# A change to a kernel

A Trainium2 kernel in raw Bass. Each change is traced through the code before it is run; then its result is given, and at the end why.

## The inputs

From the reference program:

~~~python
D_MODEL = 1024
BATCH = 1
SEQ = 512
DEPTH = 2
CHUNK = 64
MEM_LEN = 256
SGU_BLOCK = 128
A_GROUPS = 4
A_WIDTH = D_MODEL // 2
A_GROUP_DIM = A_WIDTH // A_GROUPS
POOL_WINDOWS = (2, 4, 8, 16)
B_WIDTH = D_MODEL // 2
B_GROUP_DIM = B_WIDTH // len(POOL_WINDOWS)
C_WIDTH = D_MODEL
CONV_K = 3
XATTN_HEADS = 4
XATTN_HEAD_DIM = D_MODEL // XATTN_HEADS
D_FF = ((8 * D_MODEL // 3 + 127) // 128) * 128
FFN_CONV_K = 3
LN_EPS = 1e-5
DEEPNORM_ALPHA = (2 * DEPTH) ** 0.25
DEEPNORM_BETA = (8 * DEPTH) ** -0.25
N_EVEN = (DEPTH + 1) // 2
N_ODD = DEPTH // 2
DEPTH_2 = 1
HEAD_DIM = 64
D_RWKV = 512
D_ATT = 512
D_MIX = D_RWKV + D_ATT
N_RWKV_HEADS = D_RWKV // HEAD_DIM
N_ATT_HEADS = D_ATT // HEAD_DIM
LORA_W = 64
LORA_A = 64
N_LEFT_CHUNKS = 8
BAND = (N_LEFT_CHUNKS + 1) * CHUNK
REL_CLIP = 128
N_REL = CHUNK + REL_CLIP
RMS_EPS = 1e-6
GN_EPS = 64e-5
D_SHIFT = 4 * D_RWKV + LORA_W + LORA_A
D_IN = D_SHIFT + 4 * D_ATT
_drawn_inputs = setup_inputs
def setup_inputs(seed=0):
    out = dict(first_inputs(seed))
    for name, value in second_inputs(seed + 1).items():
        if name != "x":
            out[name + "_2"] = value
    return out
def setup_inputs(seed=0):
    import zlib
    import numpy as np
    out = dict(_drawn_inputs(seed))
    spreads = {}
    factors = {'sgu_ln_g': 7.416,
     'sgu_ln_b': 8.0,
     'sgu_b': 2.964,
     'ffn_conv_b': 8.0,
     'b_ada_2': 4.616,
     'w2_2': 5.457,
     'k_k_2': 39.01,
     'k_a_2': 6.187,
     'lnx_g_2': 4.535,
     'lnx_b_2': 26.996,
     'q_norm_g_2': 8.0,
     'k_norm_g_2': 8.0,
     'rel_bias_2': 6.832}
    for name, (base, spread) in spreads.items():
        noise = np.random.default_rng([zlib.crc32(name.encode()), seed]).standard_normal(out[name].shape)
        drawn = base * np.exp(spread * noise) if base else spread * noise
        out[name] = jnp.asarray(drawn.astype(out[name].dtype))
    for name, factor in factors.items():
        out[name] = (out[name] * factor).astype(out[name].dtype)
    return out
~~~

## The kernel

This version passes the check below. Parts that the changes do not touch are left out, as marked.

~~~python
from contextlib import ExitStack
import concourse.bass as bass
from concourse import mybir
F = mybir.dt.float32
FR = mybir.dt.float32r
ALU = mybir.AluOpType
ACT = mybir.ActivationFunctionType
AX = mybir.AxisListType
P = 128
D = 1024
T = 512
DFF = 2816
ALPHA = 4.0 ** 0.25
NR = 4
NH = 5
# ... lines 16 to 29 left out
    def up(self, *names):
        self.n += self.step
        for name in names:
            self.values[name] = self.n
        self.latest[self.engine] = (self.sem, self.n)
        return self.sem, self.step
    def at(self, name):
        return self.sem, 1 if self.counted is None else self.counted[name]
class Banks:
# ... lines 39 to 41 left out
    def take(self, name):
        i = self.idle.pop(0)
        self.former[name], self.holder[i], self.place[name] = self.holder.get(i), name, i
        return self.tiles[i]
    def back(self, *names):
        self.idle += [self.place[name] for name in names]
    def tile(self, name):
        return self.tiles[self.place[name]]
    def vacant(self, name):
        old = self.former[name]
        if old is None or self.counted is None:
            return []
        return [self.counted[old]]
    def empties(self, name, sig, *events):
        got = sig.up(*events)
        self.values[name] = (sig.sem, sig.n)
        return got
def build(nc, I, out):
    with ExitStack() as ctx:
# ... lines 61 to 70 left out
        SCR = sb("SCR", [P, 3136])
        CST = sb("CST", [P, 144])
        VEC = sb("VEC", [P, 384])
        SM = sb("SM", [P, 256])
        with ExitStack() as operands:
            XH, XL = [operands.enter_context(nc.sbuf_tensor(name, [P, 8, T], FR)) for name in ("XH", "XL")]
# ... lines 77 to 88 left out
        d_tok = [nc.dram_tensor(f"token_sums{l}", (11, P, 768), F, kind="Internal").ap() for l in range(2)]
# ... lines 90 to 95 left out
        for engines in (None, nc):
            latest, sigs = {}, {}
            def sig(name, engine, step=1):
                if name not in sigs:
                    sigs[name] = Sig(semaphore(name), step, engine, latest, counted and counted[0][name])
                return sigs[name]
# ... lines 102 to 115 left out
def programs(nc, I, out, sig, ps, latest, XR, XH, XL, RAW, WH, WL, VH, VL, MH, ML, GB, BIG, BIGR, LATE, LATER, LAST, SCR, SCRR, CST,
# ... lines 117 to 123 left out
    def big(off, n, a=None):
        v = BIG[:, off:off + n]
        return v if a is None else v.rearrange("p (a b) -> p a b", a=a)
# ... lines 127 to 131 left out
    vcol, rows_of = {}, {}
    for name, n in VEC_ROWS:
        vcol[name] = sum(k for _, k in VEC_ROWS[:len(vcol)])
    def vec(name, j=0):
        return VEC[:, vcol[name] + j:vcol[name] + j + 1]
    chunks, first = [], {}
    def w_cols(w, k0, pieces):
        v = w[k0:k0 + 256, :].rearrange("(k p) n -> p k n", p=P)
        at, got = 0, []
# ... lines 141 to 143 left out
        chunks.append((got, at, None))
    def w_block(stage, w, c0, n=512, rows=1024):
        first[stage] = len(chunks)
        for k in range(0, rows, 256):
            w_cols(w, k, [(c0, n)])
    def w_columns(stage, w, c0, n, wide=128):
        first[stage] = len(chunks)
        for c in range(c0, c0 + n, wide):
            for r in range(0, 1024, 131072 // wide):
                chunks.append(([(None, wide, w[r:r + 131072 // wide, c:c + wide].rearrange("(k p) n -> p k n", p=P))], 512, None))
    def w_keys(l, *parts):
        for n in parts:
            w_columns(("kvk", l, n), I["xa_wkv"][l], 128 * n, 128)
    def w_values(l, *parts):
# ... lines 158 to 164 stand in the diff
        first["ffn", l] = len(chunks)
        w = I["ffn_w_down"][l]
        for name, k in FAST:
            if name == "a":
                chunks.append(([((0, 1), 512, w[128 * k:128 * k + 128, 0:512].unsqueeze(1)),
# ... lines 170 to 178 stand in the diff
    w_keys(0, 0, 1, 2, 3, 4, 5, 6)
    for l in range(2):
        if l == 0:
            for b, c0 in enumerate((512, 1024, 0)):
# ... lines 183 to 187 left out
        else:
            w_keys(1, 2)
            for b, c0 in enumerate((1024, 2048, 1536, 2560, 0, 512)):
# ... lines 191 to 222 left out
    n_in2, n_out2 = first["in2", "k"], first["out2", 0]
# ... lines 224 to 234 left out
    w_hi, w_lo = sig("w_hi", "A"), sig("w_lo", "V")
    gemm, turn = sig("gemm", "PE"), sig("turn", "PE")
    x_hi, x_lo = sig("x_hi", "A"), sig("x_lo", "V")
    cst_in, vec_in = sig("cst_in", "dma", 16), sig("vec_in", "dma", 16)
    mem_in = [sig(f"mem_in{q}", "dma", 16) for q in range(2)]
    x_in = [sig(f"x_in{t}", "dma", 16) for t in range(4)]
    gb_in, mixw_in = sig("gb_in", "dma", 16), sig("mixw_in", "dma", 16)
    rel_in, rel_out, early_in = [sig(n, "dma", 16) for n in ("rel_in", "rel_out", "early_in")]
    ada_in = [sig(f"ada_in{i}", "dma", 16) for i in range(4)]
    kv_out = sig("kv_out", "A")
    start_v = sig("start_v", "V")
    ln_v, ln_g = sig("ln_v", "V"), sig("ln_g", "G")
    mix_pe, mix_a, mix_v, mix_g = sig("mix_pe", "PE"), sig("mix_a", "A"), sig("mix_v", "V"), sig("mix_g", "G")
    xa_pe, xa_a, xa_v = sig("xa_pe", "PE"), sig("xa_a", "A"), sig("xa_v", "V")
    ffn_a, ffn_v = sig("ffn_a", "A"), sig("ffn_v", "V")
# ... lines 250 to 256 stand in the diff
        while made["hi"] < min(n, n_chunks):
            i = made["hi"]
            w = chunks[i][1]
            e.wait_ge(*w_in[raw_of[i]].at(i))
            if before(half_of, i) is not None:
                e.wait_ge(*gemm.at(("used", before(half_of, i))))
            if half_of[i] > 2 and i >= n_out2:
                e.wait_ge(*x_lo.at(("y2", 7)))
            e.activation(halves_of(i)[0][:, :, 0:w], raw(i)[:, :, 0:w], ACT.Copy).then_inc(*w_hi.up(i))
            made["hi"] += 1
    def lo_to(e, n):
        while made["lo"] < min(n, n_chunks):
            i = made["lo"]
            w = chunks[i][1]
            wh, wl = halves_of(i)
            e.wait_ge(*w_hi.at(i))
            e.tensor_tensor(wl[:, :, 0:w], raw(i)[:, :, 0:w], wh[:, :, 0:w].bitcast(F),
                            ALU.subtract).then_inc(*w_lo.up(i))
            made["lo"] += 1
    def load_to(e, n):
        while made["w"] < min(n, n_chunks):
            i = made["w"]
            if before(raw_of, i) is not None:
                e.wait_ge(*w_lo.at(before(raw_of, i)))
# ... lines 281 to 297 left out
    def gemm_t(e, stage, nm, ntok=T, side=None, ready=None, order=(0, 1, 2, 3)):
        i0 = first[stage]
        bs = [ps.take((stage, m)) for m in range(nm)]
        for c in range(4):
            i = i0 + c
            wh, wl = halves_of(i)
            e.wait_ge(*w_lo.at(i))
            for m in range(nm):
# ... lines 306 to 308 left out
                for k in range(2):
                    kt = 2 * c + k
                    if ready and m == 0:
                        e.wait_ge(*ready(kt))
# ... lines 313 to 315 left out
                    if kt == 7:
                        r.then_inc(*gemm.up((stage, m), *[("used", i)] * (m == nm - 1)))
                    elif m == nm - 1 and k == 1:
                        r.then_inc(*gemm.up(("used", i)))
# ... lines 320 to 324 left out
    def gemm_c(e, stage, nm, side=None, per=2, each=iter(())):
        for m in range(nm):
# ... lines 327 to 329 left out
            e.wait_ge(*w_lo.at(i))
            for w in ps.vacant((stage, m)):
                e.wait_ge(*w)
            for kt in range(8):
                r = mm3(e, b[:, :], wh[:, kt, :], wl[:, kt, :], XH[:, kt, :], XL[:, kt, :], kt == 0, kt == 7)
                if kt == 7:
                    r.then_inc(*gemm.up((stage, m), ("used", i)))
# ... lines 337 to 340 left out
    def keys_pe(e, l, *parts, ready=None):
        for n in parts:
# ... lines 343 to 345 left out
            e.wait_ge(*w_lo.at(i))
            for w in ps.vacant(("kvk", l, n)):
                e.wait_ge(*w)
            for kt in range(8):
                if ready:
                    e.wait_ge(*ready(kt))
                r = mm3(e, b[:, 0:256], wh[:, kt, :], wl[:, kt, :], MH[:, kt, :], ML[:, kt, :], kt == 0, kt == 7)
            r.then_inc(*gemm.up(("kvk", l, n), ("used", i)))
            ps.back(("kvk", l, n))
    def values_pe(e, l, n):
        bs = [ps.take(("kvv", l, n, t)) for t in range(2)]
        for c in range(2):
            i = first["kvv", l, n] + c
            wh, wl = [columns(w, 256) for w in halves_of(i)]
            e.wait_ge(*w_lo.at(i))
            for t in range(2):
# ... lines 362 to 368 left out
                if c:
                    r.then_inc(*gemm.up(("kvv", l, n, t), *[("used", i)] * t))
                elif t:
                    r.then_inc(*gemm.up(("used", i)))
# ... lines 373 to 385 left out
    def gemm_late(e, stage, nm, turned, order=(0, 1, 2, 3), fill=None):
        i0 = first[stage]
        bs = [ps.take((stage, m)) for m in range(nm)]
        for half in range(2):
            if half and fill:
                fill()
            e.wait_ge(*x_lo.at((turned, 2 * half + 1, 1)))
            cs = slice(256 * half, 256 * half + 256)
            for c in range(4):
                i = i0 + c
                wh, wl = halves_of(i)
                if half == 0:
                    e.wait_ge(*w_lo.at(i))
                for m in range(nm):
# ... lines 400 to 402 left out
                    for k in range(2):
# ... lines 404 to 407 left out
                        if half and kt == 7:
                            r.then_inc(*gemm.up((stage, m), *[("used", i)] * (m == nm - 1)))
                        elif half and m == nm - 1 and k == 1:
                            r.then_inc(*gemm.up(("used", i)))
                if half == 0 and c in (0, 2):
                    t = 2 + c // 2
                    e.wait_ge(*ln_v.at((turned, t)))
                    turn_pe(e, turned, t)
        ps.back(*[(stage, m) for m in order])
    def gemm_n(e, stage, xs, nc4, nt=4, final=None, ready=None, side=None):
        i0 = first[stage]
        bs = [ps.take((stage, t)) for t in range(nt)]
        cut = nc4 - 4 if final else nc4
        def part(c, t):
            i = i0 + c
            wh, wl = halves_of(i)
            if t == 0:
                e.wait_ge(*w_lo.at(i))
            if c == 0:
                for w in ps.vacant((stage, t)):
                    e.wait_ge(*w)
            for k in range(2):
                kt = 2 * c + k
                if ready and t == 0:
                    e.wait_ge(*ready(kt))
                xh, xl = xs(kt, t)
                r = mm3(e, bs[t][:, :], xh, xl, wh[:, k, :], wl[:, k, :], kt == 0, kt == 2 * nc4 - 1)
            if c == nc4 - 1:
                r.then_inc(*gemm.up((stage, t), *[("used", i)] * (t == nt - 1)))
            elif t == nt - 1:
                r.then_inc(*gemm.up(("used", i)))
# ... lines 439 to 467 left out
    def turn_dve(e, n, t, hi=XH, lo=XL, halves=(0, 1)):
        for q in halves:
            e.wait_ge(*x_hi.at((n, t, q)))
            e.tensor_tensor(lo[:, 4 * q:4 * q + 4, 128 * t:128 * t + 128], k4(ps.tile((n, t, q))[:, :]),
                            hi[:, 4 * q:4 * q + 4, 128 * t:128 * t + 128].bitcast(F),
                            ALU.subtract).then_inc(*ps.empties((n, t, q), x_lo, (n, t, q)))
# ... lines 474 to 484 left out
        keys_pe(e, 0, 0, ready=lambda kt: x_lo.at(("mem", 1, kt // 4)))
# ... lines 486 to 523 left out
    def start_dve(e):
# ... lines 525 to 538 left out
        e.tensor_copy(VEC[:, :], ps.tile("vec")[:, 0:384]).then_inc(*ps.empties("vec", start_v, "vec"))
        e.wait_ge(*c_a.at("tanh"))
        e.tensor_scalar(ca, ca, 0.5, 0.5, ALU.mult, ALU.add).then_inc(*start_v.up("half"))
        e.wait_ge(*start_v.at("half"))
# ... lines 543 to 546 left out
    def vec_rows():
        def wide(v):
            return v.rearrange("a (m c) -> (a m) c", c=P)
        at = {
            "fcw0": I["ffn_conv_w"][0].rearrange("k (m c) -> (k m) c", c=P),
            "fcw1": I["ffn_conv_w"][1].rearrange("k (m c) -> (k m) c", c=P),
            "ccw": I["c_conv_w"][0].rearrange("k (m c) -> (k m) c", c=P),
            "fcb0": wide(I["ffn_conv_b"][0:1]), "fcb1": wide(I["ffn_conv_b"][1:2]),
            "rk": I["r_k_2"][0].rearrange("(a b) c -> a (b c)", b=2),
# ... lines 556 to 560 left out
        got = []
# ... lines 562 to 574 left out
    def load_gb(e, name, g, b):
        e.dma_start(GB[:, 0:D], g.partition_broadcast(P)).then_inc(*gb_in.up())
        e.dma_start(GB[:, 1024:1024 + D], b.partition_broadcast(P)).then_inc(*gb_in.up(name))
# ... lines 578 to 595 left out
    def norm_g_dve(e, x, n, t, nstat, g, loaded):
        e.wait_ge(*latest["V"])
        e.bn_aggr(mv[:, t, :], stats[:, t, 0:nstat, :]).then_inc(*ln_v.up((n, t, "aggr")))
        e.wait_ge(*ln_v.at((n, t, "aggr")))
        e.wait_ge(*loaded)
        e.scalar_tensor_tensor(out=x, in0=x, scalar=mv[:, t, 0:1], in1=g, op0=ALU.subtract,
                               op1=ALU.mult).then_inc(*ln_v.up((n, t, "g")))
    def norm_b_dve(e, x, n, t, b):
        e.wait_ge(*ln_v.at((n, t, "g")))
        e.wait_ge(*ln_g.at((n, t)))
        e.scalar_tensor_tensor(out=x, in0=x, scalar=rs[:, t:t + 1], in1=b, op0=ALU.mult,
                               op1=ALU.add).then_inc(*ln_v.up((n, t)))
    def norm_pool(e, n, t):
        e.wait_ge(*ln_v.at((n, t, "aggr")))
# ... lines 610 to 612 left out
    def ln_in_dve(e, stage, j, t):
        o = XR[:, t, 512 * j:512 * j + 512]
        e.wait_ge(*gemm.at((stage, t)))
        e.scalar_tensor_tensor(out=o, in0=o, scalar=ALPHA, in1=ps.tile((stage, t))[:, :], op0=ALU.mult,
                               op1=ALU.add).then_inc(*ps.empties((stage, t), ln_v, (stage, t, "in")))
        e.wait_ge(*ln_v.at((stage, t, "in")))
        e.bn_stats(stats[:, t, j, :], o).then_inc(*ln_v.up((stage, t, "stats")))
    def out_ln_pe(e, n, ready):
        def behind(t):
            e.wait_ge(*ln_v.at((n, t)))
            turn_pe(e, n, t)
# ... lines 624 to 628 left out
    def rows_ln_act(e, n, i):
        turn_act(e, n, 0)
        hi_to(e, i + 1 + NH)
        turn_act(e, n, 1)
        hi_to(e, i + 4 + NH)
# ... lines 634 to 815 left out
    def c_dve(e, turned):
        e.wait_ge(*gemm.at(("down", 0, 4, 1)))
# ... lines 818 to 845 left out
        for j in range(8):
            e.wait_ge(*x_hi.at(("c", j)))
            e.tensor_tensor(XL[:, j, :], cv[:, j, :], XH[:, j, :].bitcast(F), ALU.subtract).then_inc(*x_lo.up(("c", j)))
# ... lines 849 to 911 left out
    def cross_act(e, l, turned):
# ... lines 913 to 922 left out
        e.wait_ge(*x_lo.at(("ab" if l == 0 else "c", 7)))
# ... lines 924 to 976 left out
    def cross_dve(e, l, turned):
# ... lines 978 to 1001 left out
        def values(h):
            for d in range(2):
                e.wait_ge(*x_hi.at(("xa", l, 2 * h + d)))
                e.tensor_tensor(XL[:, 2 * h + d, :], ps.tile(("pv", l, h, d))[:, :], XH[:, 2 * h + d, :].bitcast(F),
                                ALU.subtract).then_inc(*ps.empties(("pv", l, h, d), x_lo, ("xa", l, 2 * h + d)))
# ... lines 1007 to 1030 left out
    mod = SM[:, 148:172]
# ... lines 1032 to 1043 left out
    def ada_step_pe(e):
        def step(nb, k):
            if k == 10:
# ... lines 1047 to 1050 left out
                e.wait_ge(*ada_v.at(("acc", nb, 7)))
# ... lines 1052 to 1057 left out
    def ada_step_dve(e):
        def step(nb, k):
            a = 4 * nb + k // 2
            if k == 0:
# ... lines 1062 to 1067 left out
                e.tensor_scalar(acc, ada[a % 4][:, 0, :], ca[:, 0:1], None, ALU.mult).then_inc(*ada_v.up(("acc", nb, 0)))
            elif k < 8:
                e.wait_ge(*ada_in[a % 4].at(a))
                e.wait_ge(*ada_v.at(("acc", nb, k - 1)))
                e.scalar_tensor_tensor(out=acc, in0=ada[a % 4][:, k % 2, :], scalar=ca[:, k:k + 1], in1=acc, op0=ALU.mult,
                                       op1=ALU.add).then_inc(*ada_v.up(("acc", nb, k)))
            elif k == 11:
                e.wait_ge(*ada_pe.at(nb))
                e.tensor_tensor(mod[:, 4 * nb:4 * nb + 4], VEC[:, vcol["ba"] + 4 * nb:vcol["ba"] + 4 * nb + 4],
                                ps.tile(("ada", nb))[:, 0:4], ALU.add).then_inc(*ps.empties(("ada", nb), ada_v, ("mod", nb)))
        return step
    def ada_load(e, a):
# ... lines 1080 to 1082 left out
        else:
            e.wait_ge(*ada_v.at(("acc", (a - 4) // 4, 2 * (a % 4) + 1)))
# ... lines 1085 to 1120 left out
        j, key = 2 * nb + i, (("up", l, nb), 2 + i)
# ... lines 1122 to 1173 left out
        e.scalar_tensor_tensor(out=c, in0=g[:, 0:512], scalar=vec(f"fcw{l}", j), in1=c, op0=ALU.mult,
                               op1=ALU.add).then_inc(*ffn_v.up(("c", l, j)))
    def gated_dve(e, l, nb, i):
        j = 2 * nb + i
        e.wait_ge(*ffn_a.at(("gelu", l, j)))
# ... lines 1179 to 1186 stand in the diff
    def token_place(l):
        return (late(1536, 512), late(2816, 256)) if l == 0 else (late(5120, 512), late(5632, 256))
    def token_sums(e, l, k):
        pair_of, last = token_place(l)
        s3, s2 = pair_of[:, 0:256], pair_of[:, 256:512]
        a11, a21, a12, a22 = hT[:, k, 0:256], hT[:, k, 256:512], hT[:, 11 + k, 0:256], hT[:, 11 + k, 256:512]
        if k:
            e.wait_ge(*tok_out.at((l, k - 1)))
# ... lines 1195 to 1201 left out
        e.tensor_tensor(a21, a21, a22, ALU.subtract).then_inc(*ffn_v.up(("s1", l, k)))
# ... lines 1203 to 1205 left out
        e.tensor_tensor(last, a12, s2, ALU.add).then_inc(*ffn_v.up(("s", l, k)))
    def token_out(e, l, k):
        pair_of, last = token_place(l)
        e.wait_ge(*ffn_v.at(("s", l, k)))
        e.dma_start(d_tok[l][k][:, 0:512], pair_of).then_inc(*tok_out.up())
# ... lines 1211 to 1218 stand in the diff
        else:
# ... lines 1220 to 1236 stand in the diff
        if n < 2:
            if l:
                return [x[:, 2 * n:2 * n + 2, :].rearrange("p a n -> p (a n)") for x in (MH, ML)]
            return [LATER[:, at:at + 512] for at in ((512, 1024), (2304, 3328))[n]]
        if name == "C":
            w = 256 * pair(q)
            return [BIGR[:, 1024 * q + i * w:1024 * q + i * w + w] for i in range(2)]
        s = RINGED.index(n) % 8
        return XH[:, s, :], XL[:, s, :]
    def item_from(n):
        name, k = ITEMS[n]
# ... lines 1248 to 1258 stand in the diff
        if name in "AB":
            return x
        if name in "CD":
            return x[:, 0:256 * pair(k)].rearrange("p (k n) -> p k n", n=256)
        return x.rearrange("p (u k n) -> p k u n", u=2, k=2)[:, 0:pair(k), :, :]
    def item_hi(e, l, n):
        name, k = ITEMS[n]
        if n < 2:
            e.wait_ge(*(gemm.at(("kvv", 1, 3, 1)) if l else xa_pe.at(("pv", 0, 3, 1))))
        elif name == "C":
            for a in range(2 * k, 2 * k + pair(k)):
                e.wait_ge(*x_lo.at(("item", l, ITEMS.index(("A", a)))))
        elif RINGED.index(n) < 8:
            e.wait_ge(*gemm.at((("up", l, 10), 3)))
        else:
            e.wait_ge(*gemm.at(("used", first["ffn", l] + item_last(RINGED[RINGED.index(n) - 8]))))
        if name == "A":
# ... lines 1276 to 1282 stand in the diff
    def item_lo(e, l, n):
        e.wait_ge(*x_hi.at(("item", l, n)))
        hi, lo = item_home(l, n)
        e.tensor_tensor(item_view(n, lo), item_from(n), item_view(n, hi).bitcast(F), ALU.subtract).then_inc(
            *x_lo.up(("item", l, n)))
    def sums_pool(e, l, step):
        w = I["ffn_w_down"][l]
        place = {"t2": 0, "t3": 1, "t1": 2, "t4": 3}
        def part(name, g):
            return d_sum[l][6 * g:6 + 5 * g, :, place[name], :].rearrange("k p n -> p k n")
        def block(r, c, g):
            return w[1408 * r + 768 * g:1408 * r + 768 + 640 * g, 512 * c:512 * c + 512].rearrange("(k p) n -> p k n", p=P)
        def copied(name, g, src):
            e.dma_start(part(name, g), src).then_inc(*sum_in[name][g].up((l, "copy")))
        def added(name, g, src):
            e.wait_ge(*sum_in[name][g].at((l, "copy")))
            e.dma_start(part(name, g), src, accum_op=ALU.add).then_inc(*sum_in[name][g].up(l))
        for g in range(2):
            if step == 0:
                copied("t1", g, block(0, 1, g))
                copied("t3", g, block(0, 1, g))
            if step == 1:
                added("t1", g, block(0, 0, g))
                added("t3", g, block(1, 1, g))
            if step == 2:
                e.wait_ge(*sum_in["t3"][g].at(l))
                copied("t2", g, part("t3", g))
            if step == 3:
                added("t2", g, block(0, 0, g))
            if step == 4:
                e.wait_ge(*sum_in["t2"][g].at(l))
                copied("t4", g, part("t2", g))
            if step == 5:
                added("t4", g, block(1, 0, g))
# ... lines 1317 to 1330 stand in the diff
        if l == 0:
            values_pe(e, 1, 0)
        ps.back((("up", l, 10), 0), (("up", l, 10), 1))
        def operand(m, at):
            hi, lo = item_home(l, m)
            return hi[:, at:at + 128], lo[:, at:at + 128]
        def ready(m):
            e.wait_ge(*x_lo.at(("item", l, m)))
        def product(key, m, at, i, k, start, stop):
            wh, wl = halves_of(i)
            xh, xl = operand(m, at)
            return mm3(e, ps.tile(key)[:, :], xh, xl, wh[:, k, :], wl[:, k, :], start, stop)
        for s, (name, k) in enumerate(ITEMS[0:22]):
            e.wait_ge(*w_lo.at(i0 + s))
            ready(s)
            of = ((1, 0), (5, 256)) if name == "A" else ((6, 256), (7, 0))
            for half, (p, at) in enumerate(of):
                for u in range(2):
                    key = ("down", l, p, u)
                    if k == 0:
                        ps.take(key)
                        for w in ps.vacant(key):
                            e.wait_ge(*w)
                    r = product(key, s, at + 128 * u, i0 + s, half, k == 0, k == 10)
                    names = [key] * (k == 10) + [("used", i0 + s)] * (half and u)
                    if names:
# ... lines 1357 to 1411 stand in the diff
        item_hi(e, l, 4)
        if l == 0:
# ... lines 1414 to 1420 stand in the diff
                    e.activation(U[u], ps.tile(("down", l, 1, u))[:, :], ACT.Copy).then_inc(
                        *ps.empties(("down", l, 1, u), dn_a, ("u", l, u)))
# ... lines 1423 to 1444 stand in the diff
        def x(t, j):
            return XR[:, t, 512 * j:512 * j + 512]
        def stats_of(t, j):
            e.bn_stats(stats[:, t, j, :], x(t, j)).then_inc(*ln_v.up((n, t, j, "stats")))
        def scaled(t, j, src):
            return e.scalar_tensor_tensor(out=x(t, j), in0=x(t, j), scalar=ALPHA, in1=src, op0=ALU.mult, op1=ALU.add)
        def add(p, t, j):
            key = ("down", l, p, t % 2)
            e.tensor_tensor(x(t, j), x(t, j), ps.tile(key)[:, :], ALU.add).then_inc(*ps.empties(key, ln_v, (n, t, j)))
            e.wait_ge(*ln_v.at((n, t, j)))
# ... lines 1455 to 1464 stand in the diff
                stats_of(t, 1)
            else:
                e.wait_ge(*gemm.at(("down", l, 4, u)))
                e.wait_ge(*ln_v.at((n, "x21", u)))
                add(4, t, 0)
                stats_of(t, 0)
            norm_g_dve(e, XR[:, t, :], n, t, 2, GB[:, 0:1024], gb_in.at(n))
        def row_end(t):
# ... lines 1473 to 1479 stand in the diff
                    scaled(u, 0, U[u]).then_inc(*ln_v.up((n, "x11", u)))
                if s == 21:
                    e.wait_ge(*gemm.at(("down", l, 6, u)))
# ... lines 1483 to 1510 stand in the diff
            if s == 5:
# ... lines 1512 to 1541 stand in the diff
    def square_act(e, t):
        e.wait_ge(*ln_v.at((("ffn", 1), t)))
        if t:
            e.wait_ge(*rms_a.at(("sq", t - 1)))
        e.activation(SCR[:, 0:1024], XR[:, t, :], ACT.Square, accum_out=ss[:, t:t + 1]).then_inc(*rms_a.up(("sq", t)))
    def xn_act(e, t):
        e.wait_ge(*rms_g.at(t))
        e.activation(xn[:, t, :], XR[:, t, :], ACT.Copy, scale=rq[:, t:t + 1]).then_inc(*rms_a.up(("xn", t)))
    def rms_pool(e, t):
        e.wait_ge(*rms_a.at(("sq", t)))
        e.tensor_scalar(ss[:, t:t + 1], ss[:, t:t + 1], 1.0 / D, 1e-6, ALU.mult, ALU.add).then_inc(*rms_g.up(("ms", t)))
        e.wait_ge(*rms_g.at(("ms", t)))
# ... lines 1554 to 1559 stand in the diff
        e.dma_start(L[3].rearrange("p (h k) -> p h k", h=8),
                    bass.AP(tensor=d_rel.tensor, offset=0, ap=[[1, 128], [384, 8], [1, 256]])).then_inc(*early_in.up())
        e.dma_start(exch, I["cstd"]).then_inc(*early_in.up("early"))
    B = [big(2048 * i, 2048) for i in range(6)]
# ... lines 1564 to 1568 left out
    h_pe, h_a, h_v = sig("h_pe", "PE"), sig("h_a", "A"), sig("h_v", "V")
    p2_pe, p2_a, p2_v, p2_g = sig("p2_pe", "PE"), sig("p2_a", "A"), sig("p2_v", "V"), sig("p2_g", "G")
    at_pe, at_a, at_v, at_g = sig("at_pe", "PE"), sig("at_a", "A"), sig("at_v", "V"), sig("at_g", "G")
    spx, spg, spb = sig("spill_x", "dma", 16), sig("spill_g", "dma", 16), sig("spill_b", "dma", 16)
# ... lines 1573 to 1607 left out
    def bias_dve(e, m):
        e.wait_ge(*p2_pe.at(("bias", m)))
        e.tensor_copy(VH[3 + m // 2][:, m % 2, :], ps.tile(("bias", m))[:, :]).then_inc(
            *ps.empties(("bias", m), p2_v, ("bias", m)))
    def h_rows_act(e):
        e.dma_start(d_x, XR[:, :, :].rearrange("p a b -> p (a b)")).then_inc(*spx.up("x"))
        e.wait_ge(*rms_v.at("s1"))
        for k in range(8):
            h = hs[k % 4]
            if k % 2:
                e.wait_ge(*h_pe.at(k))
                if k >= 4:
                    e.wait_ge(*x_lo.at(("h2", k - 4)))
                e.activation(h, ps.tile(("h", k))[:, :], ACT.Identity, scale=s1[:, k:k + 1], bias=mod[:, k:k + 1]).then_inc(
# ... lines 1622 to 1626 left out
    def h_rows_dve(e):
        def low(k):
            e.wait_ge(*x_hi.at(("h2", k)))
            e.tensor_tensor(XL[:, k, :], hs[k % 4], XH[:, k, :].bitcast(F), ALU.subtract).then_inc(*x_lo.up(("h2", k)))
        e.wait_ge(*rel_out.at("rel"))
        e.wait_ge(*rms_v.at("s1"))
        e.wait_ge(*rms_a.at(("xn", 3)))
        for k in range(8):
            if k % 2 == 0:
                e.wait_ge(*h_pe.at(k))
                if k >= 4:
                    e.wait_ge(*x_lo.at(("h2", k - 4)))
# ... lines 1639 to 1715 left out
    def att_turns(scores, normed, turned, values):
        ready = []
        for n in range(0, 38, 2):
            for j in ready:
                values(j)
            ready = []
# ... lines 1722 to 1846 left out
        j, key = MU[name] + m, (("in2", name), m)
# ... lines 1848 to 1854 left out
        o, key = HOME[name][m][:, 1:512], (("in2", name), m)
# ... lines 1856 to 1925 left out
        key = (("in2", name), t)
# ... lines 1927 to 1959 left out
    def dense_dve(e, run, norm, late, closing):
        e.tensor_scalar(omu, VEC[:, vcol["mu"]:vcol["mu"] + 17], -1.0, 1.0, ALU.mult, ALU.add).then_inc(*p2_v.up("omu"))
# ... lines 1962 to 2220 left out
    def b3(key, at=0, n=4):
# ... lines 2222 to 2495 left out
    def normed_act(e, t):
        for n in range(8):
# ... lines 2498 to 2500 left out
            if n == 7:
                e.wait_ge(*nm_pe.at(t))
                for m in range(4):
                    o = NV[t][:, 128 * m:128 * m + 128]
                    i = ps.tile(("yt", t))[:, 128 * m:128 * m + 128]
                    got = ps.empties(("yt", t), nm_a, ("yt", t)) if m == 3 else nm_a.up()
                    e.activation(o, i, ACT.Identity, scale=vec("lxg", m), bias=vec("lxb", m)).then_inc(*got)
# ... lines 2508 to 2571 left out
    def closing_dve(e):
        e.wait_ge(*st_pe.at(("y", 7)))
        e.memset(ones, 1.0).then_inc(*o_v.up())
        for n in range(12):
            if n < 2:
                for k in range(4 * n, 4 * n + 4):
                    e.tensor_scalar(dg[:, k, :], ident, mod[:, 16 + k:17 + k], None, ALU.mult).then_inc(*o_v.up(("dg", k)))
# ... lines 2579 to 2593 left out
    def split_dve(e, t):
        e.wait_ge(*x_hi.at(("yr", t)))
        e.tensor_tensor(XL[:, 0:4, 128 * t:128 * t + 128], v4(NV[t]), XH[:, 0:4, 128 * t:128 * t + 128].bitcast(F),
                        ALU.subtract).then_inc(*x_lo.up(("yr", t)))
# ... lines 2598 to 2600 left out
    def half_dve(e, m):
        e.wait_ge(*x_hi.at(("y2", 4 + m)))
        e.tensor_tensor(XL[:, 4 + m, :], sga[m], XH[:, 4 + m, :].bitcast(F), ALU.subtract).then_inc(*x_lo.up(("y2", 4 + m)))
# ... lines 2604 to 2608 left out
        key, cs = (("out2", j), t), slice(512 * j, 512 * j + 512)
# ... lines 2610 to 2697 left out
    def out_part_pe(e, t, c):
# ... lines 2699 to 2701 left out
        if c == 0:
            for w in ps.vacant((("out2", 0), t)):
                e.wait_ge(*w)
            e.wait_ge(*x_lo.at(("yr", t)))
        if c >= 2:
            e.wait_ge(*x_lo.at(("y2", 2 * c + 1)))
        if t == 0:
            e.wait_ge(*w_lo.at(i))
# ... lines 2710 to 2713 left out
        if c == 3:
            r.then_inc(*gemm.up((("out2", 0), t), *[("used", i)] * (t == 3)))
            ps.back((("out2", 0), t))
        elif t == 3:
            r.then_inc(*gemm.up(("used", i)))
# ... lines 2719 to 2746 left out
    def scalar(e):
# ... lines 2748 to 2750 left out
        for l in range(2):
# ... lines 2752 to 2755 left out
            out_ln_act(e, ("xa", l))
            up_act(e, l, ("xa", l))
# ... lines 2758 to 2760 left out
    def gpsimd(e):
        e.memset(one, 1.0).then_inc(*ada_g.up("one"))
        start_pool(e)
        ab_pool(e)
        for l in range(2):
            for name, after, g, b in (("mix", "xa", "ln_xa_g", "ln_xa_b"), ("xa", "ffn", "ln_ffn_g", "ln_ffn_b"),
# ... lines 2767 to 2776 stand in the diff
                    early_pool(e)
                for t in range(4):
                    norm_pool(e, (name, l), t)
                    if (name, l) == ("ffn", 1):
                        rms_pool(e, t)
                k = l + (after == "mix")
                if k < 2:
# ... lines 2784 to 2794 stand in the diff
        start_sync(e)
        load_to(e, first["up", 1, 0] + ahead)
        for a in range(4):
            ada_load(e, a)
        slot = 0
        for nb in range(1, 11):
            for c in range(4):
                for half in range(2):
# ... lines 2803 to 2864 left out
~~~

## The check

Each version is built for the chip and then run in the instruction-level simulator with its race detector on. The run must end, and the outputs must be finite and agree with the reference within bounds. A version can fail by a data race, a semaphore race, a deadlock, NaN or inf, wrong values, a read of memory that it has not written, or a refusal by the build. The simulator fills memory that was never written with NaN and refuses most reads of bytes that still belong to an earlier tile.

## Change 1, to the kernel above

~~~diff
--- before.py
+++ after.py
@@ -158,7 +158,7 @@
         for n in parts:
             w_columns(("kvv", l, n), I["xa_wkv"][l], 1024 + 256 * n, 256, 256)
     FAST = [(name, q + i) for q in range(0, 11, 2) for name in "ab" for i in range(min(2, 11 - q))]
-    FAST += [("c", k) for k in range(11)] + [("e", q) for q in range(6)]
+    FAST += [(name, q) for name in "cde" for q in range(6)]
     def pair(q):
         return min(2, 11 - 2 * q)
     def w_fast(l):
@@ -170,9 +170,10 @@
                                 ((1, 2), 512, d_sum[l][k][:, 2:3, :])], 512, ("t1", l, k)))
             if name == "b":
                 chunks.append(([((0, 2), 512, d_sum[l][k][:, 0:2, :])], 512, ("t3", l, k)))
-            if name == "c":
-                chunks.append(([((0, 2), 512, w[1408 + 128 * k:1536 + 128 * k, :].rearrange("p (k n) -> p k n", k=2))],
-                               512, None))
+            if name in "cd":
+                c = 512 * "cd".index(name)
+                chunks.append(([((0, pair(k)), 512, w[1408 + 256 * k:1408 + 256 * k + 128 * pair(k), c:c + 512].rearrange(
+                    "(k p) n -> p k n", p=P))], 512, None))
             if name == "e":
                 v = d_sum[l][2 * k:2 * k + pair(k)]
                 chunks.append(([((0, pair(k)), 512, v[:, :, 3, :].rearrange("k p n -> p k n"))], 512, ("t4", l, 2 * k + pair(k) - 1)))
@@ -250,7 +251,7 @@
     ada_pe, ada_v, ada_g = sig("ada_pe", "PE"), sig("ada_v", "V"), sig("ada_g", "G")
     c_a = sig("c_act", "A")
     sum_in = {name: [sig(f"sum_{name}{g}", "dma", 16) for g in range(2)] for name in ("t1", "t2", "t3", "t4")}
-    tok_out, tok_in = sig("tok_out", "dma", 16), [sig(f"tok_in{i}", "dma", 16) for i in range(2)]
+    tok_out, tok_in = sig("tok_out", "dma", 16), [sig(f"tok_in{i}", "dma", 16) for i in range(3)]
     dn_a = sig("dn_a", "A")
     made = {"hi": 0, "lo": 0, "w": 0}
     def hi_to(e, n):
@@ -1179,8 +1180,8 @@
         e.tensor_tensor(hT[:, j, :], gc[i], ps.tile((("up", l, nb), i))[:, :], ALU.mult).then_inc(
             *ps.empties((("up", l, nb), i), ffn_v, ("h", l, j)))
     ITEMS = [(name.upper(), k) for name, k in FAST if name in "ab"]
-    ITEMS += [(name, q) for q in range(6) for name in "CD"] + [("E", q) for q in range(6)]
-    ring = [big(11264 + 512 * i, 512) for i in range(2)]
+    ITEMS += [(name, q) for name in "CDE" for q in range(6)]
+    ring = [big(11264, 512), big(11776, 512), SCR[:, 2568:3080]]
     LOADED = [("B", k) for k in range(11)] + [("D", q) for q in range(6)]
     U = [SCR[:, 1028 + 512 * u:1540 + 512 * u] for u in range(2)]
     Y = [SCR[:, 512 * u:512 * u + 512] for u in range(2)]
@@ -1211,8 +1212,8 @@
         e.dma_start(d_tok[l][k][:, 512:768], last).then_inc(*tok_out.up((l, k)))
     def token_in(e, l, i):
         name, k = LOADED[i]
-        if i >= 2:
-            e.wait_ge(*x_lo.at(("item", l, ITEMS.index(LOADED[i - 2]))))
+        if i >= 3:
+            e.wait_ge(*x_lo.at(("item", l, ITEMS.index(LOADED[i - 3]))))
         elif l == 0:
             e.wait_ge(*rel_out.at("rel"))
             e.wait_ge(*xa_pe.at(("pv", 0, 3, 1)))
@@ -1220,17 +1221,14 @@
             e.wait_ge(*xa_pe.at(("pv", 1, 3, 1)))
         if name == "B":
             e.wait_ge(*tok_out.at((l, k)))
-            e.dma_start(ring[i % 2], d_tok[l][k][:, 0:512]).then_inc(*tok_in[i % 2].up((l, i)))
+            e.dma_start(ring[i % 3], d_tok[l][k][:, 0:512]).then_inc(*tok_in[i % 3].up((l, i)))
         else:
             e.wait_ge(*tok_out.at((l, 10)))
-            e.dma_start(ring[i % 2][:, 0:256 * pair(k)].rearrange("p (k n) -> p k n", n=256),
+            e.dma_start(ring[i % 3][:, 0:256 * pair(k)].rearrange("p (k n) -> p k n", n=256),
                         d_tok[l][2 * k:2 * k + pair(k), :, 512:768].rearrange("k p n -> p k n")).then_inc(
-                *tok_in[i % 2].up((l, i)))
+                *tok_in[i % 3].up((l, i)))
     def item_last(n):
-        name, q = ITEMS[n]
-        if name in "AB":
-            return n
-        return 22 + min(2 * q + 1, 10) if name in "CD" else 33 + q
+        return n if n < 22 else {"D": 28, "E": 34}[ITEMS[n][0]] + ITEMS[n][1]
     RINGED = [n for kind in ("AB", "D", "E") for n in range(2, 40) if ITEMS[n][0] in kind]
     def item_home(l, n):
         name, q = ITEMS[n]
@@ -1248,11 +1246,11 @@
         if name == "A":
             return hT[:, k, :]
         if name == "B":
-            return ring[k % 2]
+            return ring[k % 3]
         if name == "C":
             return hT[:, 11 + 2 * k:11 + 2 * k + pair(k), 0:256]
         if name == "D":
-            return ring[(11 + k) % 2][:, 0:256 * pair(k)].rearrange("p (k n) -> p k n", n=256)
+            return ring[(11 + k) % 3][:, 0:256 * pair(k)].rearrange("p (k n) -> p k n", n=256)
         return hT[:, 11 + 2 * k:11 + 2 * k + pair(k), 256:512].rearrange("p k (u n) -> p k u n", u=2)
     def item_view(n, x):
         name, k = ITEMS[n]
@@ -1276,7 +1274,7 @@
             e.wait_ge(*ffn_v.at(("s1", l, k)))
         elif name in "BD":
             i = LOADED.index((name, k))
-            e.wait_ge(*tok_in[i % 2].at((l, i)))
+            e.wait_ge(*tok_in[i % 3].at((l, i)))
         else:
             e.wait_ge(*ffn_v.at(("h", l, 10 + 2 * k + pair(k))))
         e.activation(item_view(n, item_home(l, n)[0]), item_from(n), ACT.Copy).then_inc(*x_hi.up(("item", l, n)))
@@ -1317,14 +1315,14 @@
     def tokens_pool(e, l):
         for k in range(9):
             token_out(e, l, k)
-            if k > 1 and k < 4:
-                token_in(e, l, k - 2)
+            if 2 < k < 6:
+                token_in(e, l, k - 3)
     def down_pool(e, l):
-        for i in range(2, 17):
+        for i in range(3, 17):
             token_in(e, l, i)
-            if i == 3:
+            if i == 6:
                 token_out(e, l, 9)
-            if i == 7:
+            if i == 8:
                 token_out(e, l, 10)
     def down_pe(e, l):
         n, i0 = ("ffn", l), first["ffn", l]
@@ -1357,55 +1355,44 @@
                         r.then_inc(*gemm.up(*names))
             if k == 10:
                 ps.back(*[("down", l, p, u) for p, _ in of for u in range(2)])
-        for k in range(11):
-            i, mc = i0 + 22 + k, 22 + 2 * (k // 2)
-            e.wait_ge(*w_lo.at(i))
-            for half, p in enumerate((2, 3)):
-                if k % 2 == 0:
-                    ready(mc + half)
-                for u in range(2):
-                    key = ("down", l, p, u)
-                    if k == 0:
-                        ps.take(key)
-                        for w in ps.vacant(key):
-                            e.wait_ge(*w)
-                    r = product(key, mc + half, 256 * (k % 2) + 128 * u, i, half, k == 0, k == 10)
-                    names = [key] * (k == 10) + [("used", i)] * (half and u)
-                    if names:
-                        r.then_inc(*gemm.up(*names))
-        ps.back(*[("down", l, p, u) for p in (2, 3) for u in range(2)])
-        def last(q, u):
-            i, m = i0 + 33 + q, 34 + q
+        def part(name, q, u):
+            i, m, key = i0 + FAST.index((name, q)), ITEMS.index((name.upper(), q)), ("down", l, {"c": 2, "d": 3, "e": 4}[name], u)
             if u == 0:
                 e.wait_ge(*w_lo.at(i))
                 ready(m)
+            if q == 0:
+                ps.take(key)
+                for w in ps.vacant(key):
+                    e.wait_ge(*w)
             for k in range(pair(q)):
-                r = product(("down", l, 4, u), m, 256 * u + 128 * k, i, k, (q, k) == (0, 0), (q, k) == (5, 0))
-            names = [("down", l, 4, u)] * (q == 5) + [("used", i)] * u
+                at = 256 * u + 128 * k if name == "e" else 256 * k + 128 * u
+                r = product(key, m, at, i, k, (q, k) == (0, 0), q == 5)
+            names = [key] * (q == 5) + [("used", i)] * u
             if names:
                 r.then_inc(*gemm.up(*names))
         def behind(t):
             if l == 0:
                 e.wait_ge(*ln_v.at((n, t)))
                 turn_pe(e, n, t)
-        for u in range(2):
-            ps.take(("down", l, 4, u))
-            for w in ps.vacant(("down", l, 4, u)):
-                e.wait_ge(*w)
-        for q in range(2):
+        for q in range(6):
             for u in range(2):
-                last(q, u)
-        for u in range(2):
-            for q in range(2, 6):
-                last(q, u)
-                if (u, q) in ((0, 5), (1, 3)):
-                    behind(u)
-        ps.back(*[("down", l, 4, u) for u in range(2)])
+                part("c", q, u)
+        ps.back(("down", l, 2, 0), ("down", l, 2, 1))
+        for name in "de":
+            for q in range(2):
+                for u in range(2):
+                    part(name, q, u)
+            for u in range(2):
+                for q in range(2, 6):
+                    part(name, q, u)
+                    if name == "e" and (u, q) in ((0, 5), (1, 3)):
+                        behind(u)
+        ps.back(*[("down", l, p, u) for p in (3, 4) for u in range(2)])
     def items_at(s):
         got = [s + 8] if s < 14 else []
         got += [ITEMS.index(("C", q)) for q, at in enumerate((2, 6, 10, 13, 16, 18)) if at == s]
-        got += [ITEMS.index(("D", q)) for q in range(6) if 14 + q == s]
-        return got + [ITEMS.index(("E", q)) for q, at in enumerate((20, 21, 23, 25, 27, 29)) if at == s]
+        got += [ITEMS.index(("D", q)) for q, at in enumerate((14, 16, 17, 19, 22, 23)) if at == s]
+        return got + [ITEMS.index(("E", q)) for q, at in enumerate((24, 26, 28, 29, 30, 31)) if at == s]
     def down_act(e, l):
         n, i0 = ("ffn", l), first["ffn", l]
         limit = n_in2 if l else n_chunks
@@ -1414,7 +1401,7 @@
             values_act(e, 1, 0)
         for m in (5, 6, 7):
             item_hi(e, l, m)
-        for s in range(33):
+        for s in range(34):
             if s == 20:
                 for u in range(2):
                     e.wait_ge(*gemm.at(("down", l, 1, u)))
@@ -1423,22 +1410,19 @@
             hi_to(e, min(i0 + s + 1 + NH, limit))
             for m in items_at(s):
                 item_hi(e, l, m)
-        hi_to(e, min(i0 + 35 + NH, limit))
         if l == 0:
-            rows_ln_act(e, n, i0 + 35)
+            hi_to(e, i0 + 36 + NH)
+            rows_ln_act(e, n, i0 + 36)
             return
-        for t in range(2):
+        for t in range(3):
             square_act(e, t)
             xn_act(e, t)
-        square_act(e, 2)
-        hi_to(e, n_in2 + 1)
-        xn_act(e, 2)
         bias_act(e, 0)
         bias_act(e, 1)
+        square_act(e, 3)
         hi_to(e, n_in2 + 2)
-        square_act(e, 3)
+        xn_act(e, 3)
         hi_to(e, n_in2 + 3)
-        xn_act(e, 3)
     def down_dve(e, l):
         n, i0 = ("ffn", l), first["ffn", l]
         limit = n_in2 if l else n_chunks
@@ -1455,10 +1439,6 @@
         def row(t):
             u = t % 2
             if t < 2:
-                e.wait_ge(*gemm.at(("down", l, 2, u)))
-                e.wait_ge(*ln_v.at((n, "x11", u)))
-                add(2, t, 0)
-                stats_of(t, 0)
                 e.wait_ge(*gemm.at(("down", l, 3, u)))
                 e.wait_ge(*ln_v.at((n, "x12", u)))
                 add(3, t, 1)
@@ -1473,7 +1453,7 @@
             norm_b_dve(e, XR[:, t, :], n, t, GB[:, 1024:2048])
         for m in (4, 5, 6, 7):
             item_lo(e, l, m)
-        for s in range(33):
+        for s in range(34):
             for u in range(2):
                 if s == 20:
                     e.wait_ge(*dn_a.at(("u", l, u)))
@@ -1483,28 +1463,41 @@
                     e.wait_ge(*ln_v.at((n, "x11", u)))
                     e.tensor_tensor(U[u], U[u], ps.tile(("down", l, 6, u))[:, :], ALU.add).then_inc(
                         *ps.empties(("down", l, 6, u), ln_v, (n, "sum", u)))
+                if s == 22:
                     e.wait_ge(*ln_v.at((n, "sum", u)))
                     e.wait_ge(*gemm.at(("down", l, 5, u)))
                     e.tensor_tensor(Y[u], ps.tile(("down", l, 5, u))[:, :], U[u], ALU.subtract).then_inc(
                         *ps.empties(("down", l, 5, u), ln_v, (n, "y", u)))
-                if s == 22:
-                    e.wait_ge(*gemm.at(("down", l, 7, u)))
-                    scaled(2 + u, 0, ps.tile(("down", l, 7, u))[:, :]).then_inc(*ln_v.up((n, "ax21", u)))
                 if s == 23:
                     e.wait_ge(*ln_v.at((n, "y", u)))
                     scaled(u, 1, Y[u]).then_inc(*ln_v.up((n, "x12", u)))
                 if s == 24:
+                    e.wait_ge(*gemm.at(("down", l, 7, u)))
+                    scaled(2 + u, 0, ps.tile(("down", l, 7, u))[:, :]).then_inc(*ln_v.up((n, "ax21", u)))
+                if s == 25:
                     scaled(2 + u, 1, Y[u]).then_inc(*ln_v.up((n, "ax22", u)))
-                if s == 25:
+                if s == 26:
                     e.wait_ge(*ln_v.at((n, "ax22", u)))
                     e.tensor_tensor(x(2 + u, 1), x(2 + u, 1), ps.tile(("down", l, 7, u))[:, :], ALU.subtract).then_inc(
                         *ps.empties(("down", l, 7, u), ln_v, (n, "x22", u)))
-                if s == 26:
+                if s == 27:
                     e.wait_ge(*ln_v.at((n, "ax21", u)))
                     e.tensor_tensor(x(2 + u, 0), x(2 + u, 0), U[u], ALU.add).then_inc(*ln_v.up((n, "x21", u)))
                 if s == 28:
+                    e.wait_ge(*gemm.at(("down", l, 2, u)))
+                    add(2, u, 0)
+                    stats_of(u, 0)
+                if s == 29:
                     e.wait_ge(*ln_v.at((n, "x22", u)))
                     stats_of(2 + u, 1)
+            if s == 30:
+                row(0)
+            if s == 31:
+                row_end(0)
+            if s == 32:
+                row(1)
+            if s == 33:
+                row_end(1)
             lo_to(e, min(i0 + s + 1 + NH, limit))
             if s == 1:
                 token_sums(e, l, 9)
@@ -1512,30 +1505,29 @@
                 token_sums(e, l, 10)
             for m in items_at(s):
                 item_lo(e, l, m)
-        for t in range(4):
-            if l == 0 and t == 2:
-                turn_dve(e, n, 0)
-            if l == 0 and t == 3:
-                lo_to(e, i0 + 36 + NH)
-            row(t)
-            if l == 0 and t == 2:
-                turn_dve(e, n, 1)
-            if l == 0 and t == 3:
-                lo_to(e, i0 + 37 + NH)
-            row_end(t)
-            if t < 2:
-                lo_to(e, min(i0 + 34 + t + NH, limit))
-            if l and t == 0:
-                e.wait_ge(*ada_v.at(("mod", 5)))
-                e.scalar_tensor_tensor(out=s1, in0=mod[:, 8:16], scalar=1.0, in1=VEC[:, vcol["ng"]:vcol["ng"] + 8],
-                                       op0=ALU.add, op1=ALU.mult).then_inc(*rms_v.up("s1"))
-        if l == 0:
-            lo_to(e, i0 + 38 + NH)
+        if l:
+            e.wait_ge(*ada_v.at(("mod", 5)))
+            e.scalar_tensor_tensor(out=s1, in0=mod[:, 8:16], scalar=1.0, in1=VEC[:, vcol["ng"]:vcol["ng"] + 8],
+                                   op0=ALU.add, op1=ALU.mult).then_inc(*rms_v.up("s1"))
+            for t in range(2, 4):
+                row(t)
+                if t == 3:
+                    bias_dve(e, 2)
+                row_end(t)
+            bias_dve(e, 3)
+            e.wait_ge(*rms_g.at(3))
+            lo_to(e, n_in2 + 1)
             return
-        bias_dve(e, 2)
-        bias_dve(e, 3)
-        e.wait_ge(*rms_g.at(3))
-        lo_to(e, n_in2 + 1)
+        lo_to(e, i0 + 36 + NH)
+        turn_dve(e, n, 0)
+        row(2)
+        turn_dve(e, n, 1)
+        lo_to(e, i0 + 37 + NH)
+        row_end(2)
+        row(3)
+        lo_to(e, i0 + 38 + NH)
+        row_end(3)
+        lo_to(e, i0 + 39 + NH)
     s1, ss, rq = SM[:, 172:180], SM[:, 180:184], SM[:, 184:188]
     xn = big(0, 4096, 4)
     rms_a, rms_v, rms_g = sig("rms_a", "A"), sig("rms_v", "V"), sig("rms_g", "G")
@@ -1554,6 +1546,7 @@
         e.tensor_tensor(rq[:, t:t + 1], ss[:, t:t + 1], nhalf[:, 0:1], ALU.pow).then_inc(*rms_g.up(t))
     def early_pool(e):
         e.wait_ge(*gemm.at(("used", first["ffn", 1] + 3)))
+        e.wait_ge(*x_lo.at(("item", 1, ITEMS.index(("D", 3)))))
         e.dma_start(w2a2[0:64, :], I["w2_2"][0]).then_inc(*early_in.up())
         e.dma_start(w2a2[64:128, :], I["a2_2"][0]).then_inc(*early_in.up())
         e.wait_ge(*rel_out.at("rel"))
@@ -2767,10 +2760,16 @@
                                       ("ffn", "mix", "ln_mix_g", "ln_mix_b")):
                 if name == "mix":
                     sums_pool(e, l, 1)
+                    if l:
+                        sums_pool(e, l, 2)
                 if name == "xa":
-                    sums_pool(e, l, 3)
+                    sums_pool(e, l, 3 + l)
+                    if l:
+                        sums_pool(e, l, 5)
                 if name == "ffn":
-                    sums_pool(e, l, 5)
+                    if l == 0:
+                        sums_pool(e, 0, 5)
+                        sums_pool(e, 1, 0)
                     tokens_pool(e, l)
                     down_pool(e, l)
                 if (name, l) == ("ffn", 1):
@@ -2784,11 +2783,9 @@
                     e.wait_ge(*ln_v.at(((name, l), 3)))
                     load_gb(e, (after, k), I[g][k], I[b][k])
                 if name == "mix":
-                    sums_pool(e, l, 2)
-                if name == "xa":
+                    sums_pool(e, l, 2 + l)
+                if name == "xa" and l == 0:
                     sums_pool(e, l, 4)
-                if (name, l) == ("ffn", 0):
-                    sums_pool(e, 1, 0)
         second_pool(e)
     def sync(e):
         ahead = NH + NR
~~~

### Trace

1. Hunks in order.
 - FAST: "c" becomes q 0..5 and a new "d" gets q 0..5; their chunks are `pair(k)` row blocks by 512 columns.
 - `tok_in` gets three semaphores.
 - ITEMS are reordered to all C, D, E; `ring` gets a third slot, `SCR[:, 2568:3080]`.
 - `token_in`, `item_from`, `item_hi` use modulo 3; `item_last` is rewritten.
 - `tokens_pool`/`down_pool` shift their indices.
 - `down_pe`: `part` serves c, d, e on banks 2, 3, 4.
 - `items_at`: new times for D and E.
 - `down_act`: loop to 34; one `hi_to` moves under `l == 0`; the l = 1 tail is rearranged.
 - `down_dve`: partial sums shift, rows 0 and 1 enter the loop, both tails are rewritten.
 - `early_pool`: one more wait. `gpsimd`: `sums_pool` steps move.

2. Chunk count. The old list has 22 + 11 + 6 = 39 entries. The new one has 22 + 6 + 6 + 6 = 40, one chunk each: ab 0..21, c 22..27, d 28..33, e 34..39, relative to `i0`. For c, q = 5 gives pair 1, rows 1408+1280 to 1408+1408 = 2816 = DFF, so the last block is in bounds.

3. Ring slots. LOADED index: Bk = k, Dq = 11+q. `ring[k % 3]` and `ring[(11 + k) % 3]` agree with the writer's `ring[i % 3]`. Slot 2 ends at 3080 of 3136 columns, and U ends at 2052, so no overlap shows with U or Y. Other users of `SCR[:, 2568:3080]` during the up stage stand in omitted lines; nothing is concluded about them. D3 is index 14, 14 % 3 = 2, the last user of slot 2, which is what `early_pool` newly waits for.

4. Does Pool starve? `token_in(3)` waits for B0's low half (item 2), `token_in(6)` for B3 (item 7); item 7 is made before the loop. `token_out(9)` follows, fed by `token_sums(e, l, 9)` at s = 1. `token_in(7)` and `(8)` wait for items 10 and 11, made at s = 2 and 3, then `token_out(10)`. `token_in(9)` waits for item 14 at s = 6 and feeds item 19 at s = 11. D0 (i = 11) waits for B8, item 18 at s = 10, and is used at s = 14; D5 waits for D2, made at s = 17, and is used at s = 23. No cycle.

5. Homes of D and E. RINGED index of Dq is 20+q, so it waits for use of item 14+q; D0 at s = 14 waits for chunk 14. With five half buffers, `hi_to` at s makes chunk s+5 after use of chunk s, so that holds already. E0 (index 26) waits for item 20; E2 waits for D0, chunk 28, at s = 28; E5 waits for D3, chunk 31, at s = 31. `item_last` gives exactly 28+q. Use of chunk 30 comes after u = 0 has gone through q = 5, needing chunk 33, whose halves were made at s = 28. No cycle there.

6. Banks. A10 gives back 1 and 5, B10 gives back 6 and 7. Taken in that order, c gets 1's banks (emptied at s = 20 by ACT), d gets 5's (emptied at s = 22), e gets 6's (emptied at s = 21). Each take is followed by `ps.vacant`. Ordered.

7. Tail for l = 0. ACT's last loop call is `hi_to(i0 + 39)`, then `hi_to(e, i0 + 36 + NH)` = i0+41 makes chunks 39 and 40, which wait for use of 34 and 35. DVE then runs `lo_to(e, i0 + 36 + NH)` before `row(2)`. Chunk 39 is split before PE's `part("e", 5, 0)` has to finish, and `behind(0)` finds row 0 normalised at s = 31. This path moves.

8. Tail for l = 1: who splits chunk 39? `limit` is `n_in2`, which lies no lower than i0+40. In ACT's loop the last trip s = 33 calls `hi_to(e, min(i0 + s + 1 + NH, limit))` = i0+39, and `while made["hi"] < min(n, n_chunks)` stops with chunk i0+38. The old `hi_to(e, min(i0 + 35 + NH, limit))` after the loop, which reached every chunk for both layers, is gone; its replacement stands under `if l == 0`. The next ACT call on this path is `hi_to(e, n_in2 + 2)`, after `square_act(e, 0..2)`, two `bias_act` and `square_act(e, 3)`.

9. DVE for l = 1. At s = 33 `lo_to` also stops at i0+39, so chunk i0+38 is its last. The removed `lo_to(e, min(i0 + 34 + t + NH, limit))` used to cover the rest. Now come `s1`, then `row(2)`, beginning with `e.wait_ge(*gemm.at(("down", l, 4, u)))` for u = 0. The next `lo_to` is `lo_to(e, n_in2 + 1)`, after both rows and `rms_g.at(3)`.

10. PE for l = 1. `("down", 1, 4, 0)` is raised only by `part("e", 5, 0)` (`[key] * (q == 5)`). That call first does `e.wait_ge(*w_lo.at(i))` with i = i0 + FAST.index(("e", 5)) = i0+39. So DVE's `row(2)` waits for PE, PE waits for chunk 39's low half, and that half stands later in DVE's own stream. ACT is caught too: `square_act(e, 2)` waits for `ln_v` of row 2 before it reaches the `hi_to` that makes chunk 39's high half. Could another printed call make it? `norm_g_dve`, `norm_b_dve`, `bias_dve`, `square_act` and `xn_act` call neither `hi_to` nor `lo_to`, and the signals `w_hi` and `w_lo` belong to ACT and DVE. The cycle holds on every schedule.

11. Remaining place: `sums_pool(e, 1, 0)` now runs before `tokens_pool(e, 0)`. It issues `copied("t1", ...)` before Pool has waited on that same semaphore for layer 0's `added("t1", ...)` (t3 has its wait in step 2). The Trainium skill's DMA page warns that two DMAs in flight on one semaphore can together meet a wait meant for the first. A reader of layer 0's t1 chunks could see this; the waiting lines in `load_to` are left out. It is a possible semaphore race, in practice separated by a long time.

12. Weighing. The t1 hazard depends on omitted lines and on how strictly the increments are judged. The missing split of chunk i0+39 in layer 1 stops DVE, PE and ACT on each other for certain. The forecast is a deadlock in the second layer's down projection.

Verdict before the run: it deadlocks (chance of passing: 3 in 100).

### Result

The version deadlocked.

~~~text
DeadlockException: Deadlock detected!
simulate(): machine quiescent with 13 timeline(s) still parked — deadlock:
  Core 0: DVE waits for PE, PE waits for DVE.
  Core 0: DVE is stuck at I-13673 (EventSemaphore, just before kernel.py:1437): gemm (Sem106) is 434 and must be >= 435. PE I-7730 (Matmult, kernel.py:296) would add 1, but comes 3 instructions after I-7727, where PE is stuck; 63 more instructions would add to it.
  Core 0: PE is stuck at I-7727 (EventSemaphore, just before kernel.py:294): w_lo (Sem105) is 283 and must be >= 284. DVE I-13704 (TensorTensor, kernel.py:274) would add 1, but comes 19 instructions after I-13673, where DVE is stuck; 41 more instructions would add to it.
  Core 0: ACT is stuck at I-16494 (
~~~

## Trying a fix

Steps 8 to 10 found it: DVE at `gemm` 434 of 435 is `row(2)`; PE at `w_lo` 283 of 284 is chunk `i0 + 39`. Both layer-1 tails need that chunk before any row wait. Step 11's uncounted `t1` increments also need Pool's wait.

~~~diff
--- before.py
+++ after.py
@@ -1304,4 +1304,5 @@
                 added("t3", g, block(1, 1, g))
             if step == 2:
+                e.wait_ge(*sum_in["t1"][g].at(l))
                 e.wait_ge(*sum_in["t3"][g].at(l))
                 copied("t2", g, part("t3", g))
@@ -1415,4 +1416,5 @@
             rows_ln_act(e, n, i0 + 36)
             return
+        hi_to(e, min(i0 + 35 + NH, limit))
         for t in range(3):
             square_act(e, t)
@@ -1507,4 +1509,5 @@
                 item_lo(e, l, m)
         if l:
+            lo_to(e, min(i0 + 35 + NH, limit))
             e.wait_ge(*ada_v.at(("mod", 5)))
             e.scalar_tensor_tensor(out=s1, in0=mod[:, 8:16], scalar=1.0, in1=VEC[:, vcol["ng"]:vcol["ng"] + 8],
~~~

With NH = 5 both calls reach `i0 + 40`, so chunk `i0 + 39` is made; its halves wait only for use of chunk `i0 + 34`, whose items and banks are ready earlier. The new `t1` wait is met by DMAs already issued, and orders layer 1's increments after those counted. The remaining risk is a race that the deadlock hid: the third ring slot in `SCR`, or the biases and `xn` in the layer-1 tail, which rest partly on lines left out. Chance of passing: 80 in 100.

The patched version passed the check.

The run confirms that the two split calls end the deadlock; the patched version was not run on a chip. They need not precede "any row wait": `lo_to` follows `row(0)` and `row(1)`, and must precede `row(2)`. Nor do the halves of chunk `i0 + 39` wait only for use of chunk `i0 + 34`, which itself rests on the left-out `half_of` lines: the high half also waits for the chunk's load (`w_in`), and the low half for the high one (`w_hi`). The need of the `t1` wait is a guess at left-out readers. It holds `t2`'s copy back, in layer 1 too, where no later `t1` increment follows. It could stand before `sums_pool(e, 1, 0)`.

## Why change 1 failed

DVE and ACT run their queues in order, so a split placed behind a wait for its own consumer never runs. Before the change the catch-up calls that followed the loops covered the last chunk in both layers. The waits are semaphore waits, so a chip would hang too, as the Trainium skill's page "Debugging Trainium Hangs" describes for unsatisfiable waits (not run).

The trace in hindsight. Steps 8 to 10 decided it and hold. The ACT part of step 10 is likely: the message cuts off before naming that wait. "With five half buffers" in step 5, and the waits for use of 34 and 35 in step 7, rest on left-out `half_of` lines. Step 3 left other users of the third ring slot open; the patched version keeps that slot, so the simulator's check accepts it, while the chip stays unsettled. Step 11 left the `t1` semaphore open; the deadlock message names no `t1` wait, and as the patched version adds a wait there, its pass does not show whether the order without it was enough.

To carry over. When a change adds an entry to a chunk list or drops a catch-up call on one branch, recompute for each layer the exclusive bound that every producer loop reaches, and check that the last chunk is made before the producing engine's first wait on a result that needs that chunk.
